# A change to a kernel

A Trainium2 kernel in Tile for eight cores. Each change is traced through the code before it is run; then its result is given, and at the end why.

## The inputs

From the reference program:

~~~python
D_MODEL = 1024
BATCH = 1
SEQ = 256
DEPTH = 2
GRID_W = 64
CTX_LEN = 256
N_MOD = 6
EPS = 1e-6
N_EVEN = (DEPTH + 1) // 2
N_ODD = DEPTH // 2
MLA_HEADS = 8
MLA_NOPE = 64
MLA_ROPE = 32
MLA_V = 64
MLA_Q_RANK = 256
MLA_KV_RANK = 128
MLA_SCALE = (MLA_NOPE + MLA_ROPE) ** -0.5
CONV_CH = 512
CONV_WIDTH = 31
AB_IN = MLA_Q_RANK + MLA_KV_RANK + MLA_ROPE + 2 * CONV_CH
AB_MIX = MLA_HEADS * MLA_V + CONV_CH
ROPE_BASE = 10000.0
Q_BLOCK = 128
HG_HEADS = 8
HG_DK = 128
HG_DV = D_MODEL // HG_HEADS
HG_F = HG_HEADS * HG_DK
HG_V = HG_HEADS * HG_DV
HG_IN = 3 * HG_F + 2 * HG_V
HG_CHUNK = 64
PEER_HEADS = 8
PEER_NKEYS = 128
PEER_EXPERTS = PEER_NKEYS * PEER_NKEYS
PEER_QDIM = 256
PEER_HALF = PEER_QDIM // 2
PEER_TOPK = 16
PEER_BLOCK = 128
kernel_name = 'hybrid_mla_conformer_hgrn2_peer_block'
_drawn_inputs = setup_float32
def setup_float32(seed: int = 0) -> dict:
    key = jax.random.key(0)
    ks = iter(jax.random.split(key, 32))
    def nrm(shape, scale):
        return jax.random.normal(next(ks), shape, jnp.float32) * scale
    def gain(shape):
        return 1.0 + nrm(shape, 0.02)
    d = D_MODEL
    return {
        'x': nrm((BATCH, SEQ, d), 1.0),
        'c': nrm((BATCH, d), 1.0),
        'ctx': nrm((BATCH, CTX_LEN, d), 1.0),
        'c_ctx': nrm((d,), 1.0),
        'ada_w': nrm((DEPTH, d, N_MOD * d), 0.5 * d ** -0.5),
        'ada_b': nrm((DEPTH, N_MOD * d), 0.02),
        'norm1_g': gain((DEPTH, d)),
        'norm2_g': gain((DEPTH, d)),
        'ab_w_in': nrm((N_EVEN, d, AB_IN), d ** -0.5),
        'mla_q_norm_g': gain((N_EVEN, MLA_Q_RANK)),
        'mla_w_uq': nrm((N_EVEN, MLA_Q_RANK, MLA_HEADS * (MLA_NOPE + MLA_ROPE)), MLA_Q_RANK ** -0.5),
        'mla_kv_norm_g': gain((N_EVEN, MLA_KV_RANK)),
        'mla_w_ukv': nrm((N_EVEN, MLA_KV_RANK, MLA_HEADS * (MLA_NOPE + MLA_V)), MLA_KV_RANK ** -0.5),
        'conv_w': nrm((N_EVEN, CONV_WIDTH, CONV_CH), CONV_WIDTH ** -0.5),
        'conv_b': nrm((N_EVEN, CONV_CH), 0.02),
        'conv_ln_g': gain((N_EVEN, CONV_CH)),
        'conv_ln_b': nrm((N_EVEN, CONV_CH), 0.02),
        'ab_w_out': nrm((N_EVEN, AB_MIX, d), AB_MIX ** -0.5),
        'hg_w_in': nrm((N_ODD, d, HG_IN), d ** -0.5),
        'hg_lower_bound': nrm((DEPTH, 2, HG_F), 0.1),
        'hg_norm_g': gain((N_ODD, HG_V)),
        'hg_w_out': nrm((N_ODD, HG_V, d), HG_V ** -0.5),
        'peer_w_q': nrm((DEPTH, d, PEER_HEADS * PEER_QDIM), d ** -0.5),
        'peer_sub_keys': nrm((DEPTH, PEER_HEADS, 2, PEER_NKEYS, PEER_HALF), PEER_HALF ** -0.5),
        'peer_u': nrm((DEPTH, PEER_EXPERTS, d), d ** -0.5),
        'peer_v': nrm((DEPTH, PEER_EXPERTS, d), 0.25),
        'final_norm_g': gain((d,)),
    }
def setup_float32(seed=0):
    import zlib
    import numpy as np
    out = dict(_drawn_inputs(seed))
    spreads = {}
    factors = {'ctx': 3.041,
     'norm1_g': 5.707,
     'norm2_g': 6.083,
     'mla_q_norm_g': 8.0,
     'mla_kv_norm_g': 8.0,
     'conv_b': 8.0,
     'conv_ln_g': 8.0,
     'conv_ln_b': 8.0,
     'hg_lower_bound': 3.781,
     'hg_norm_g': 8.0,
     'final_norm_g': 2.8}
    for name, (base, spread) in spreads.items():
        noise = np.random.default_rng([zlib.crc32(name.encode()), seed]).standard_normal(out[name].shape)
        drawn = base * np.exp(spread * noise) if base else spread * noise
        out[name] = __import__('jax').numpy.asarray(drawn.astype(out[name].dtype))
    for name, factor in factors.items():
        out[name] = (out[name] * factor).astype(out[name].dtype)
    return out
def setup_inputs():
    return {k: jnp.asarray(v).astype(jnp.bfloat16) for k, v in setup_float32(0).items()}
~~~

## The kernel

This version passes the check below. Parts that the changes do not touch are left out, as marked.

~~~python
from contextlib import nullcontext
import numpy as np
import concourse.bass as bass
import concourse.tile as tile
from concourse import mybir
AXES = ("core_a", "core_b", "hbm")
G8 = [list(range(8))]
BF = mybir.dt.bfloat16
F32 = mybir.dt.float32
U32 = mybir.dt.uint32
AF = mybir.ActivationFunctionType
ALU = mybir.AluOpType
AX = mybir.AxisListType
EPS = 1e-6
SCALE = 96 ** -0.5
def input_shard_spec():
    return {
        "ada_w": (None, None, AXES),
        "ada_b": (None, AXES),
        "hg_lower_bound": (None, None, AXES),
        "hg_norm_g": (None, AXES),
        "peer_u": (None, AXES, None),
        "peer_v": (None, AXES, None),
    }
# ... lines 25 to 38 left out
def kernel(tc, ins, outs):
# ... lines 40 to 42 left out
    V, S, PE, GP, SY = nc.vector, nc.scalar, nc.tensor, nc.gpsimd, nc.sync
# ... lines 44 to 53 left out
    with tc.sbuf_pool(name="sb", bufs=1) as sb, tc.psum_pool(name="ps", bufs=1) as ps:
        BASE = {"rowa", "rows", "cola", "identf", "identb", "ones", "epsc", "onec", "adaw", "RA", "RB", "RC", "cols", "csg", "cs", "mods0", "modg0",
                "mods1", "modg1", "modt0", "modt1", "xT", "io50", "skT", "Hg", "a10", "a11", "a20", "a21", "nsq", "nt",
                "rstd64", "rstd32", "E16", "mk8", "hmod", "lbd", "lb", "olb", "nolb", "sig2", "sig16"}
        phase, mark = {}, {}
        def enter(name):
            if "cm" in phase:
                phase["cm"].__exit__(None, None, None)
            phase["cm"] = tc.sbuf_pool(name=name, bufs=1, reuse_waits="tile")
            phase["sb"] = phase["cm"].__enter__()
        def leave():
            phase.pop("cm").__exit__(None, None, None)
        def T(shape, dt, name, bufs=1, tag=None):
            tag = tag or name
            pool = sb if tag in BASE else phase["sb"]
            return pool.tile(shape, dt, name=name, tag=tag, bufs=bufs)
        enter("m0")
        def P(shape, name, tag="mm", dt=F32):
            return ps.tile(shape, dt, name=name, tag=tag, bufs={"mm": 3, "st": 2, "tp": 1, "y": 2}[tag])
        def after(ins, first):
            tc.add_manual_dep(ins.ins, first.ins.name, mybir.DependencyInfo(mybir.DependencyClass.Sync, mybir.DependencyReason.DATA), reason="load order")
        class InOrder:
            def __init__(self, eng, key):
                self.eng, self.key = eng, key
            def __getattr__(self, name):
                def go(*a, **k):
                    with (tc.issue_after(mark[self.key].ins) if self.key in mark else nullcontext()):
                        mark[self.key] = getattr(self.eng, name)(*a, **k)
                    return mark[self.key]
                return go
        VP = InOrder(V, "vp")
        def bc(ap, shape):
            return ap.to_broadcast(shape)
        def exchange(*args, **kw):
            pool = lambda n=0: [i for i in nc.cur_bb.bb.instructions[n:] if i.engine == mark["pool"].ins.engine]
            n = len(nc.cur_bb.bb.instructions)
            exchange_(*args, **kw)
            if kw.get("stream") == "g" or "H1" in mark and kw.get("stream") is None:
                mark["xg"] = (nc.cur_bb, pool(n)[-1])
            if kw.get("stream") == "y" and mark["xg"][0] is nc.cur_bb:
                for i in pool(n):
                    tc.add_manual_dep(i, mark["xg"][1].name, mybir.DependencyInfo(mybir.DependencyClass.NoSync, mybir.DependencyReason.DATA), reason="order")
        def exchange_(dst, src, kind, pattern, stream=None, **kw):
            red = kind == "reduce"
            with tc.collective(replica_groups=G8, shared_outs=[dst], shared_ins=[src] if red else [], sems=1,
                               stream=stream) as cc:
                inc = cc.remote_dma_broadcast_einops(dst, src, remote_sem=cc.sems[0], **{kind: pattern}, **kw)
                cc.wait_inc(cc.sems[0], inc, acquire=[dst], acquire_for_writing=[src] if red else [])
        S.preload_act_table_set("natural_log_exp_and_others")
        def load_u(l, tag):
            U = T([128, 16, 1024], BF, f"U{l}", tag=tag)
            def load(lo, hi, first=None):
                for i in range(lo, hi):
                    for c in range(2):
                        d = SY.dma_start(out=U[:, i, c * 512:(c + 1) * 512], in_=ins["peer_u"][l, i * 128:(i + 1) * 128, c * 512:(c + 1) * 512])
                        if first is not None:
                            after(d, first)
            if l:
                load(0, 16)
                return U
            return U, load
        def u_transpose(U, i, tag, first, eng=None, behind=None):
            pu = P([128, 8, 128], "pu", tag, BF)
            with tc.issue_after(first.ins):
                for k in range(8):
                    PE.transpose(pu[:, k, :], U[:, i, k * 128:(k + 1) * 128], identb[:])
            if behind is None:
                (eng or S.copy)(U[:, i, :], pu[:].rearrange("p k e -> p (k e)"))
            else:
                with tc.issue_after(behind.ins):
                    (eng or S.copy)(U[:, i, :], pu[:].rearrange("p k e -> p (k e)"))
        identf = T([128, 128], F32, "identf")
        tc.keep_in_program_order(SY.dma_start(out=identf[:], in_=ident_t[:, :]))
        rowa = T([44, 128], BF, "rowa")
        rows = T([44, 128], BF, "rows")
        def rowload(eng, lo, n, src):
            return eng.dma_start(out=(rowa[lo:lo + n, :] if lo < 44 else rows[lo - 44:lo - 44 + n, :]), in_=src)
        rowload(S, 16, 8, ins["c"][:, :].rearrange("o (k p) -> (o k) p", p=128))
        rowload(S, 24, 8, ins["c_ctx"][:].rearrange("(k p) -> k p", p=128))
        tc.keep_in_program_order(rowload(SY, 32, 12, ins["ada_b"][:, :].rearrange("l (k p) -> (l k) p", p=128)))
        tc.keep_in_program_order(rowload(SY, 0, 16, ins["norm1_g"][:, :].rearrange("l (k p) -> (l k) p", p=128)))
        cw = T([31, 512], BF, "cw")
        S.dma_start(out=cw[:], in_=ins["conv_w"][0])
        def load_ada(l, first=None):
            w = T([128, 8, 768], BF, "adaw")
            for c in range(3):
                cs_ = slice(c * 256, (c + 1) * 256)
                d = SY.dma_start(out=w[:, :, cs_], in_=ins["ada_w"][l, :, cs_].rearrange("(k p) n -> p k n", p=128))
                if first is not None:
                    after(d, first)
            return w
        ada0 = load_ada(0)
        pids = nc.sync.partition_id()
        identb = T([128, 128], BF, "identb")
        V.tensor_copy(identb[:], identf[:])
        ones = T([128, 128], BF, "ones")
        V.memset(ones[:], 1.0)
        epsc = T([128, 1], F32, "epsc")
        V.memset(epsc[:], EPS)
        onec = T([128, 1], F32, "onec")
        V.memset(onec[:], 1.0)
        xw = T([128, 1024], BF, "xw")
        for part in range(3):
            for si, nm in enumerate(("x", "ctx")):
                src = ins[nm][0]
                b0 = si * 64
                if part == 0:
                    GP.dma_start(out=xw[b0 + 16:b0 + 48, :], in_=src[bass.ds(pid * 32, 32), :])
                elif part == 1:
                    GP.dma_start(out=xw[b0:b0 + 16, :], in_=src[bass.ds((pid * 32 + 240) % 256, 16), :])
                else:
                    GP.dma_start(out=xw[b0 + 48:b0 + 64, :], in_=src[bass.ds((pid * 32 + 32) % 256, 16), :])
        win = T([128, 8, 1440], BF, "win", tag="RC")
        for lo, hi in ((0, 416),):
            for k in range(0, 8, 2):
                SY.dma_start(out=win[:, k:k + 2, lo:hi], in_=ins["ab_w_in"][0, k * 128:(k + 2) * 128, lo:hi].rearrange("(k p) n -> p k n", p=128))
        wuq = T([128, 2, 768], BF, "wuq")
        for k in range(2):
            SY.dma_start(out=wuq[:, k, :], in_=ins["mla_w_uq"][0, k * 128:(k + 1) * 128, :])
        wukv = T([128, 8, 128], BF, "wukv")
        SY.dma_start(out=wukv[:], in_=ins["mla_w_ukv"][0].rearrange("p (h c) -> p h c", h=8))
        for lo, hi in ((928, 1440), (416, 928)):
            for k in range(8):
                SY.dma_start(out=win[:, k, lo:hi], in_=ins["ab_w_in"][0, k * 128:(k + 1) * 128, lo:hi])
        U0, more_u0 = load_u(0, "RB")
        more_u0(0, 12)
        cola = T([128, 44], F32, "cola")
        cols = T([128, 44], F32, "cols")
        def to_cols(src, dst, first=None):
            pr = P([128, 44], "pr", "tp", BF)
            PE.transpose(pr[:], src[:], identb[:44, :44])
            if first is None:
                V.tensor_copy(dst[:], pr[:])
            else:
                with tc.issue_after(first.ins):
                    V.tensor_copy(dst[:], pr[:])
        to_cols(rowa, cola)
        def sig_from(dst, src_ap, shape, name):
            t = T(shape, F32, name + "_t", tag="sig%d" % int(np.prod(shape[1:])))
            mark["syc"] = V.tensor_scalar(t[:], src_ap, -40.0, -1.0, ALU.max, ALU.mult)
            S.activation(t[:], t[:], AF.Exp)
            S.activation(t[:], t[:], AF.Ln, bias=onec[:])
            return S.activation(dst, t[:], AF.Exp, scale=-1.0)
# ... lines 197 to 211 left out
        rowload(S, 87, 1, ins["hg_norm_g"][:, :])
        pcw = P([128, 4, 32], "pcw", "tp", BF)
        for c in range(4):
            mark["pm"] = PE.transpose(pcw[:, c, :31], cw[:, c * 128:(c + 1) * 128], identb[:31, :31])
        cwT = T([128, 4, 31], F32, "cwT")
        with tc.issue_after(cslo.ins):
            V.tensor_copy(cwT[:], pcw[:, :, :31])
        def ada(l, w):
            pm = P([128, 6, 2, 2], "pm", "tp" if l else "st")
            with tc.issue_after(mark["pm"].ins):
                for c in range(6):
# ... lines 223 to 226 left out
            with tc.issue_after(mark["vd"].ins):
                V.tensor_tensor(mt[:], pm[:, :, 0, :], bc(cola[:, 32 + 6 * l:38 + 6 * l].unsqueeze(2), [128, 6, 2]), ALU.add)
                mark["mods"] = V.tensor_tensor(mm[:], mt[:], pm[:, :, 1, :], ALU.add)
            mg = T([128, 8, 6, 2], F32, f"modg{l}")
# ... lines 231 to 234 left out
        def diag_part(eng, c, t0, t1):
            def go():
                n = t1 - t0
                return eng.tensor_tensor(diag[:, c, t0:t1, :], bc(identb[:].unsqueeze(1), [128, n, 128]), bc(cwT[:, c, t0:t1].unsqueeze(2), [128, n, 128]), ALU.mult)
            return go
        vs = [diag_part(V, c, t0, min(t0 + 8, 31)) for c in range(2) for t0 in range(0, 31, 8)]
        gs_ = [diag_part(GP, c, t0, min(t0 + 4, 31)) for c in range(2, 4) for t0 in range(0, 31, 4)]
        dgs = [vs[:3], vs[3:6], vs[6:], gs_[:3], gs_[6:], gs_[3:6]]
        for d in dgs[0]:
# ... lines 244 to 251 left out
        GP.dma_start(out=edgec[:], in_=edge_t[bass.ds(pid, 1), :, :].rearrange("a p f -> (a p) f"))
        rope = T([96, 2, 64], F32, "rope")
        GP.dma_start(out=rope[:], in_=rope_t[bass.ds(pid, 1), :, :, :].rearrange("a p c f -> (a p) c f"))
# ... lines 255 to 264 left out
        for k in range(8):
            with tc.issue_after(mark["pml"].ins):
                PE.transpose(ptx[:, k, :], xw[:, k * 128:(k + 1) * 128], identb[:])
        for d in dgs[1][:2]:
            with tc.issue_after(xn_.ins):
# ... lines 270 to 278 left out
        def modcoef(modv, gain, mi, name):
            a = T([128, 8, 2], F32, name)
            mark["coef"] = V.scalar_tensor_tensor(a[:], modv[:, mi, :, :], 1.0, bc(gain.unsqueeze(2), [128, 8, 2]), ALU.add, ALU.mult)
            return a
        a10 = modcoef(mod0, cola[:, 0:8], 1, "a10")
# ... lines 284 to 288 left out
        def modulate(dst, hf, sl, n):
            ks = slice(hf * 4, hf * 4 + 4)
            V.tensor_tensor(dst, xnps[hf][:, :, :, sl], bc(a10[:, ks, :].unsqueeze(3), [128, 4, 2, n]), ALU.mult)
            return V.tensor_tensor(dst, dst, bc(mod0[:, 0, ks, :].unsqueeze(3), [128, 4, 2, n]), ALU.add)
        for hf in range(2):
            modulate(hx[:, hf * 4:hf * 4 + 4], hf, slice(16, 48), 32)
# ... lines 295 to 299 left out
        for hf in range(2):
            ks = slice(hf * 4, hf * 4 + 4)
            for e, sl in enumerate((slice(0, 16), slice(48, 64))):
                with tc.issue_after(mark["hlo"].ins):
                    mark["hh"] = modulate(hh_[:, ks, :, e, :], hf, sl, 16)
                S.copy(hT[:, ks, :, sl], hh_[:, ks, :, e, :])
        hparts = [hown, hlo[:]]
        wkr = T([128, 8, 2, 96], BF, "wkr")
        wqr = T([128, 2, 8, 2, 96], BF, "wqr")
        wuqr = wuq[:].rearrange("p k (h c) -> p k h c", h=8)
        def tripled(eng, dst, src, n):
            rs = []
            d0 = dst[:, :, 0, :].rearrange("p n (m c) -> p n m c", m=3)
            rs.append(eng(d0, bc(src.unsqueeze(2), [128, n, 3, 32])))
            for two in range(2):
                sw = dst[:, :, 0, 0:32].rearrange("p n (i two) -> p n i two", two=2)[:, :, :, 1 - two]
                for m in range(3):
                    rs.append(eng(dst[:, :, 1, m * 32:m * 32 + 32].rearrange("p n (i two) -> p n i two", two=2)[:, :, :, two], sw))
            return rs
        with tc.issue_after(mark["hT"].ins):
            tripled(S.copy, wkr, win[:, :, 384:416], 8)
        for k in range(2):
            mark["wqr"] = tripled(lambda o, i: tc.keep_in_program_order(GP.tensor_copy(o, i)), wqr[:, k], wuqr[:, k, :, 64:96], 8)[-1]
        for d in dgs[4]:
            with tc.issue_after(mark["wqr"].ins):
                d()
        for d in dgs[1][2:] + dgs[2][:1]:
            with tc.issue_after(mark["hh"].ins):
                d()
        puk = P([64, 8, 128], "puk", "y", BF)
        for h in range(8):
            with tc.issue_after(mark["pxn"].ins):
                PE.transpose(puk[:, h, :], wukv[:, h, 0:64], identb[:])
        wukT = T([64, 8, 128], BF, "wukT")
        with tc.issue_after(mark["hlo"].ins):
            V.tensor_copy(wukT[:], puk[:])
        def rstd_bcast(sqs, N, D, name, tag="st"):
            p = P([128, N], name + "_p", tag)
            for i, a in enumerate(sqs):
                mark["norm"] = PE.matmul(p[:], ones[:], a, start=i == 0, stop=i == len(sqs) - 1)
            r = T([128, N], F32, name, tag="rstd%d" % N, bufs=2)
            S.activation(r[:], p[:], AF.Ln, scale=1.0 / D, bias=epsc[:])
            mark["rstd"] = S.activation(r[:], r[:], AF.Exp, scale=-0.5)
            return r
        def split(src, hi, lo):
            V.tensor_copy(hi, src)
            mark["split"] = V.tensor_tensor(lo, src, hi, ALU.subtract)
        pl = P([128, 3, 2, 32], "pl", "mm")
        for c in (2, 0, 1):
            for k in range(16):
                PE.matmul(pl[:, c, :, :], win[:, k % 8, c * 128:(c + 1) * 128], hparts[k // 8][:, k % 8, :, :], start=k == 0, stop=k == 15)
        lsq = T([128, 3, 64], BF, "lsq")
        S.activation(lsq[:], pl[:].rearrange("p c s t -> p c (s t)"), AF.Square)
        rkv = rstd_bcast([lsq[:, 2, :]], 64, 128, "rkv")
        pkr = P([96, 2, 2, 32], "pkr", "st")
        for w in range(2):
            for k in range(16):
                with tc.issue_after(mark["norm"].ins):
                    lat_end = PE.matmul(pkr[:, w, :, :], wkr[:, k % 8, w, :], hparts[k // 8][:, k % 8, :, :], start=k == 0, stop=k == 15)
        lat = T([128, 3, 64], BF, "lat")
        V.memset(lat[:], 0.0)
        latf = T([128, 64], F32, "latf")
        V.scalar_tensor_tensor(latf[:], pl[:, 2, :, :].rearrange("p s t -> p (s t)"), cols[:, 26:27], rkv[:], ALU.mult, ALU.mult)
        split(latf[:], lat[:, 0, :], lat[:, 1, :])
        kra = T([96, 2, 64], F32, "kra")
        V.tensor_tensor(kra[:], pkr[:].rearrange("p w s t -> p w (s t)"), rope[:], ALU.mult)
        V.tensor_tensor(kra[:, 0, :], kra[:, 0, :], kra[:, 1, :], ALU.add)
        V.tensor_copy(lat[0:96, 2, :], kra[:, 0, :])
        V.tensor_tensor(lat[32:64, 2, :], kra[32:64, 0, :], lat[32:64, 2, :], ALU.subtract)
        wout = T([128, 8, 1024], BF, "wout")
        for k in (4, 5, 6, 7, 0, 1, 2, 3):
            d = SY.dma_start(out=wout[:, k, :], in_=ins["ab_w_out"][0, k * 128:(k + 1) * 128, :])
            after(d, lat_end)
        latg = T([128, 8, 3, 64], BF, "latg")
        exchange(latg[:].rearrange("p r a t -> p r (a t)"), lat[:].rearrange("p a t -> p (a t)"), "repeat", "R p f -> S p R f")
        rq = rstd_bcast([lsq[:, 0, :], lsq[:, 1, :]], 64, 256, "rq")
        cqf = T([128, 2, 64], F32, "cqf")
        cqn = T([128, 2, 2, 64], BF, "cqn")
        for c in range(2):
# ... lines 379 to 417 left out
        with tc.issue_after(mark['qn'].ins):
            V.tensor_tensor(qra[:], pqr[:], bc(rope[:, 0, :].unsqueeze(1), [96, 8, 64]), ALU.mult)
        V.tensor_tensor(qrb[:], pqw[:], bc(rope[:, 1, :].unsqueeze(1), [96, 8, 64]), ALU.mult)
        V.tensor_tensor(qra[:], qra[:], qrb[:], ALU.add)
        qr = T([96, 2, 8, 32], BF, "qr")
# ... lines 423 to 443 left out
        pcb = T([128, 2, 256], BF, "pcb")
        def softmax(src, i, dst, dstb):
            V.reduce_max(out=mx[:, i:i + 1], in_=src, axis=AX.X)
            V.tensor_scalar(mx[:, i:i + 1], mx[:, i:i + 1], -SCALE, None, ALU.mult)
            mark["pec"] = S.activation(dst, src, AF.Exp, scale=SCALE, bias=mx[:, i:i + 1], accum_out=sm[:, i:i + 1])
            V.reciprocal(sm[:, i:i + 1], sm[:, i:i + 1])
            V.tensor_scalar(dstb, dst, sm[:, i:i + 1], None, ALU.mult)
        def scores(dst, s_, g, nk):
            hs = slice(4 * g, 4 * g + 4)
            for n, (qi, ki) in enumerate(((0, 0), (0, 1), (1, 0))):
                mark["sc"] = PE.matmul(dst, qa[:, qi, s_, hs, :], latg[:, :, ki, 64 - nk:], start=n == 0, stop=n == 2)
                if n == 1:
                    PE.matmul(dst, qr[:, s_, hs, :], latg[0:96, :, 2, 64 - nk:], start=False, stop=False)
        pc = P([128, 4, 2, 32], "pc", "y")
        def conv(cs_, first):
            for c in cs_:
                for t in range(31):
                    with tc.issue_after(mark[first].ins):
                        mark["pc"] = PE.matmul(pc[:, c, :, :], diag[:, c, t, :], yg[:, c, :, t + 1:t + 33], start=t == 0, stop=t == 30)
# ... lines 463 to 469 left out
        for c in range(6):
            with tc.issue_after(mark['pc'].ins):
                PE.transpose(ptv[:, c, :], kst[:, c, :], identb[:])
        vt = T([128, 6, 128], BF, "vt")
        S.copy(vt[:], ptv[:])
        yc = T([128, 4, 64], F32, "yc")
        V.tensor_tensor(yc[:], pc[:].rearrange("p c s t -> p c (s t)"), bc(cols[:, 27:31].unsqueeze(2), [128, 4, 64]), ALU.add)
        ycb = T([128, 4, 64], BF, "ycb")
        V.tensor_copy(ycb[:], yc[:])
        pmu = P([128, 64], "pmu", "st")
        for c in range(4):
            PE.matmul(pmu[:], ones[:], ycb[:, c, :], start=c == 0, stop=c == 3)
        mu = T([128, 64], F32, "mu")
        S.activation(mu[:], pmu[:], AF.Copy, scale=1.0 / 512)
        V.tensor_tensor(yc[:], yc[:], bc(mu[:].unsqueeze(1), [128, 4, 64]), ALU.subtract)
        S.activation(ycb[:], yc[:], AF.Square)
        rln = rstd_bcast([ycb[:, c, :] for c in range(4)], 64, 512, "rln")
        V.tensor_tensor(yc[:], yc[:], bc(rln[:].unsqueeze(1), [128, 4, 64]), ALU.mult)
        mark["rln"] = mark["rstd"]
        for g in range(2):
            sc = P([128, 256], "sc", "mm")
# ... lines 491 to 493 left out
        for c in range(4):
            V.tensor_scalar(yc[:, c, :], yc[:, c, :], cols[:, 31 + c:32 + c], cols[:, 35 + c:36 + c], ALU.mult, ALU.add)
        sy = T([128, 4, 64], F32, "sy")
        mark["sy"] = sig_from(sy[:], yc[:], [128, 4, 64], "syy")
        ycv = T([128, 4, 64], BF, "ycv")
        mark["ycv"] = V.tensor_tensor(ycv[:], yc[:], sy[:], ALU.mult)
        pxT = T([128, 4, 256], BF, "pxT", tag="qn")
        pcT = T([128, 2, 256], BF, "pcT")
        ptp = P([128, 4, 256], "ptp", "y", BF)
        for g in range(2):
            for c in range(4):
                PE.transpose(ptp[:, c, g * 128:(g + 1) * 128], pxb[:, g, c * 128:(c + 1) * 128], identb[:])
        V.tensor_copy(pxT[:], ptp[:])
        ptq = P([128, 2, 256], "ptq", "y", BF)
        for g in range(2):
            for c in range(2):
                PE.transpose(ptq[:, c, g * 128:(g + 1) * 128], pcb[:, g, c * 128:(c + 1) * 128], identb[:])
        S.activation(pcT[:], ptq[:], AF.Copy)
        pol = P([128, 2, 256], "pol", "mm")
        for c in range(4):
            PE.matmul(pol[:, 0, :], vt[:, c, :], pxT[:, c, :], start=c == 0, stop=c == 3)
        for c in range(2):
            mark["pol"] = PE.matmul(pol[:, 1, :], vt[:, 4 + c, :], pcT[:, c, :], start=c == 0, stop=c == 1)
        ol = T([128, 2, 8, 32], BF, "ol")
        V.tensor_copy(ol[:].rearrange("p s h t -> p s (h t)"), pol[:])
        po = P([128, 4, 2, 32], "po", "mm")
        for h in range(8):
            mark["po"] = PE.matmul(po[(h % 2) * 64:(h % 2) * 64 + 64, h // 2, :, :], wukv[:, h, 64:128], ol[:, :, h, :], start=True, stop=True)
        oh = T([128, 4, 64], BF, "oh")
        V.tensor_copy(oh[:], po[:].rearrange("p h s t -> p h (s t)"))
        py = P([128, 8, 2, 32], "py", "mm")
        for f in range(8):
            pf = py[:, f, :, :].rearrange("p s t -> p (s t)")
            for c in range(4):
                PE.matmul(pf, wout[:, 4 + c, f * 128:(f + 1) * 128], ycv[:, c, :], start=c == 0, stop=False)
            for h in range(4):
                mark["py"] = PE.matmul(pf, wout[:, h, f * 128:(f + 1) * 128], oh[:, h, :], start=False, stop=h == 3)
        tmp = T([128, 8, 2, 32], F32, "tmpx", tag="qrb")
        V.tensor_tensor(tmp[:], py[:], bc(mod0[:, 2, :, :].unsqueeze(3), [128, 8, 2, 32]), ALU.mult)
        V.tensor_tensor(xT[:], xT[:], tmp[:], ALU.add)
        io50 = T([128, 50, 16], BF, "io50")
        mark["pool"] = GP.iota(io50[:], [[1, 50], [0, 16]], base=0, channel_multiplier=0, allow_small_or_imprecise_dtypes=True)
        def load_wq(l, tag):
            wq = T([128, 8, 2048], BF, f"wq{l}", tag=tag)
            for hf in range(2):
                for k in range(8):
                    for c in range(2):
                        lo = hf * 1024 + c * 512
                        SY.dma_start(out=wq[:, k, lo:lo + 512], in_=ins["peer_w_q"][l, k * 128:(k + 1) * 128, lo:lo + 512])
            return wq
        def load_sk(l):
            sk = T([128, 16, 128], BF, f"sk{l}", tag="sk")
            for h in range(0, 8, 2):
                SY.dma_start(out=sk[:, 2 * h:2 * h + 4, :], in_=ins["peer_sub_keys"][l, h:h + 2].rearrange("h c k d -> k (h c) d"))
            return sk
        def make_skT(l, sk):
            skT = T([128, 16, 128], BF, f"skT{l}", tag="skT")
            for g in range(2):
                psk = P([128, 8, 128], "psk", "tp" if l == 0 else "y", BF)
                for c in range(8):
                    PE.transpose(psk[:, c, :], sk[:, g * 8 + c, :], identb[:])
                (S.copy if g else V.tensor_copy)(skT[:, g * 8:g * 8 + 8, :], psk[:])
            return skT
        def load_v(l, first):
            Vt = T([128, 16, 1024], BF, f"V{l}", tag="RA")
            for i in range(16):
                for c in range(2):
                    d = SY.dma_start(out=Vt[:, i, c * 512:(c + 1) * 512], in_=ins["peer_v"][l, i * 128:(i + 1) * 128, c * 512:(c + 1) * 512])
                    after(d, first)
            return Vt
        sk0 = load_sk(0)
        wq0 = load_wq(0, "RC")
        def early(n, behind):
            for i in range(n[0], n[1]):
                e = i % 2
                u_transpose(U0, i, ("st", "tp", "y", "st", "y")[i % 5], mark["pc"], V.tensor_copy if e else None, mark[behind[e]])
        early((0, 1), ("rln", "ycv"))
        early((1, 4), ("sy", "ycv"))
        with tc.issue_after(mark["ycv"].ins), tc.issue_after(mark["sy"].ins), tc.issue_after(mark["po"].ins):
            skT0 = make_skT(0, sk0)
        early((4, 6), ("sy", "ycv"))
        def norm_mod(x_ap, ntok, A, B, name, seqs, mid=None, mid2=None):
            sq = T([128, 8, ntok], BF, name + "sq", tag="nsq")
            mark["h20sq"] = S.activation(sq[:].rearrange("p k (s t) -> p k s t", s=seqs), x_ap, AF.Square)
            if mid:
                mark["mid"] = mid()
            r = rstd_bcast([sq[:, k, :] for k in range(8)], ntok, 1024, name + "r")
            t = T([128, 8, seqs, 32], F32, name + "t", tag="nt")
            V.tensor_tensor(t[:], x_ap, bc(A.unsqueeze(3), [128, 8, seqs, 32]), ALU.mult)
            if mid2:
                mid2()
            h = T([128, 8, seqs, 32], BF, name, tag="hmod")
            rb = bc(r[:].rearrange("p (s t) -> p s t", s=seqs).unsqueeze(1), [128, 8, seqs, 32])
            if B is not None:
                V.tensor_tensor(t[:], t[:], rb, ALU.mult)
                mark["norm2"] = mark["h"] = V.tensor_tensor(h[:], t[:], bc(B.unsqueeze(3), [128, 8, seqs, 32]), ALU.add)
            else:
                V.tensor_tensor(h[:], t[:], rb, ALU.mult)
            return h
        def peer(l, seqs, modv, wq, skT, UT, Vt=None, hook=None, hook2=None, hook0=None, hook3=None, hook4=None, late={}):
            iot = T([128, 128, 16], BF, "iot")
            GP.iota(iot[:], [[1, 128], [0, 16]], base=0, channel_multiplier=0, allow_small_or_imprecise_dtypes=True)
            Tn = 32 * seqs
            a2 = modcoef(modv, cols[:, 8 * l:8 * l + 8], 4, f"a2{l}")
            h2 = norm_mod(xT[:, :, 0:seqs, :], Tn, a2[:, :, 0:seqs], modv[:, 3, :, 0:seqs], f"h2{l}", seqs)
            if seqs == 2:
                mid_u0()
            with tc.issue_after(mark["rstd"].ins):
                tc.keep_in_program_order(S.preload_act_table_set("gelu_and_others"))
            if hook0:
                with tc.issue_after(mark["h"].ins):
                    hook0()
            H = T([128, 8, 8, Tn], BF, f"H{l}", tag="Hg")
# ... lines 607 to 611 left out
            else:
                qT = T([128, 4, 2, 2, 2, 32], BF, f"qT{l}", tag="qT")
                GP.memset(qT[:], 0.0)
            for g in range(2):
                pq = P([128, 8, Tn], "pq", "mm")
                if g and hook4:
                    mark["pq0"] = mark["pq"]
                    hook4()
# ... lines 620 to 629 left out
            def scores_of(s_):
                if not halves:
# ... lines 632 to 634 left out
                    for a in range(4):
                        for c in range(2):
                            for r in range(2):
                                PE.matmul(p[a * 32:(a + 1) * 32, 0, c, :], qT[:, a, r, c, s_, :], skT[:, (2 * a + r) * 2 + c, :], start=r == 0, stop=r == 1)
                    return p
                p = P([128, 2, 2, 128], "psc", "y")
                for hh in range(2):
                    for h4 in range(4):
                        for c in range(2):
                            hc = (hh * 4 + h4) * 2 + c
                            PE.matmul(p[h4 * 32:(h4 + 1) * 32, hh, c, :], qT[:, hc, s_ * 32:(s_ + 1) * 32], skT[:, hc, :], start=True, stop=True)
                return p[:]
            pscs = [scores_of(s_) for s_ in range(2)]
# ... lines 648 to 650 left out
            def keys(s_, cs_=(0, 1)):
                o = sels[s_]
                if cs_ == (1,):
                    return keys_of(s_, o.vx, o.ix, cs_)
                o.eg = eg = T([128, 2, nh, 16], F32, "eg", bufs=2)
                vx = T([128, nh, 2, 2, 16], F32, "vx", bufs=2)
                ix = T([128, nh, 2, 16], U32, "ix", bufs=2)
                o.vx, o.ix = vx, ix
                keys_of(s_, vx, ix, cs_)
            def keys_of(s_, vx, ix, cs_):
                for hh in range(nh):
                    for cs in ([(c,) for c in cs_] if halves else [cs_]):
                        src = {c: pscs[s_][:, hh, c, :] for c in cs}
                        s2 = {c: T([128, 128], F32, "s2", bufs=1 if halves else 2) for c in cs}
                        for c in cs:
                            VP.max(vx[:, hh, c, 0, 0:8], src[c])
                        for c in cs:
                            VP.match_replace(s2[c][:], vx[:, hh, c, 0, 0:8], src[c], -3.0e38)
                        for c in cs:
                            VP.max_index(ix[:, hh, c, 0:8], vx[:, hh, c, 0, 0:8], src[c])
# ... lines 671 to 742 left out
            def fin(s_):
                o = sels[s_]
                eg, eqs, th = o.eg, o.eqs, o.th
                VP.tensor_scalar(th[:, 2, :, :], th[:, 1, :, :], -1.0, 1.0, ALU.mult, ALU.add)
                VP.reciprocal(th[:, 2, :, :], th[:, 2, :, :])
                VP.scalar_tensor_tensor(th[:, 1, :, :], th[:, 1, :, :], 1.0, th[:, 2, :, :], ALU.add, ALU.mult)
                hm = T([128, 2, 2, 8], F32, "hm", bufs=2)
                VP.tensor_reduce(hm[:, 0, 0:nh, 0], th[:, 1, :, :], AX.X, ALU.add)
                VP.reciprocal(hm[:, 1, 0:nh, 0], hm[:, 0, 0:nh, 0])
                VP.tensor_tensor(eg[:, 1, :, :], th[:, 1, :, :], bc(hm[:, 1, 0:nh, 0:1], [128, nh, 16]), ALU.mult)
                for hh in range(nh):
                    VP.tensor_reduce(eg[:, 0, hh, :], eqs[hh][:].rearrange("p c k -> p k c"), AX.X, ALU.add)
            def indices(dst_i, dst_j, ids, shape):
                fi = T([128] + shape, F32, "fi", bufs=2)
                VP.tensor_scalar(fi[:], ids, 1.0 / 128, -0.498, ALU.mult, ALU.add)
                VP.tensor_scalar(fi[:], fi[:], 12582912.0, -12582912.0, ALU.add, ALU.add)
                VP.tensor_copy(dst_i, fi[:])
                VP.scalar_tensor_tensor(dst_j, fi[:], -128.0, ids, ALU.mult, ALU.add)
            def index(s_):
                o = sels[s_]
                eg = o.eg
                egT = T([128, 2, 32], F32, "egT", bufs=2)
                VP.transpose(egT[:].rearrange("p c t -> p (c t)"), eg[:].rearrange("p c h s -> p (c h s)"))
                o.ij = ij = T([128, 3, 32], BF, "ij", bufs=2)
                indices(ij[:, 0, :], ij[:, 1, :], egT[:, 0, :], [32])
                VP.tensor_copy(ij[:, 2, :], egT[:, 1, :])
# ... lines 769 to 772 left out
                def hot(eng, o, x, t, n, op=ALU.is_equal):
                    ts = slice(t, t + n)
                    eng.tensor_tensor(o[:, :, ts], (iot if op == ALU.is_equal else o)[:, :, ts], bc(ij[:, x, c0 + t:c0 + t + n].unsqueeze(1), [128, 128, n]), op)
# ... lines 776 to 809 left out
            def gemm1():
                for i in range(16):
                    pz = P([128, 8, Tn], "pz", "mm")
                    for k in range(8):
                        pzs.append(PE.matmul(pz[:], UT[:, i, k * 128:(k + 1) * 128], H[:, :, k, :], start=k == 0, stop=k == 7))
                    if i in late:
                        late[i]()
                    if i == 0 and hook:
                        mark["pz"] = pzs[0]
                        mark["v"] = hook()
                    mark["pzend"] = pzs[-1]
                    gelus.append(S.activation(act[:, i, :, :], pz[:], AF.Gelu))
            pys = []
            def mult(p, Gr, eng, lo=0, hi=16):
                ap = act[:, :, :, p * 16:p * 16 + 16]
                for i in range(lo, hi, 4):
                    r = eng.tensor_tensor(ap[:, i:i + 4], ap[:, i:i + 4], Gr[:].rearrange("p r i t -> p i r t")[:, i:i + 4], ALU.mult)
                return r
# ... lines 828 to 844 left out
            def send(p, pYs):
                Ys = T([128, 8, 8, 16], BF, "Ys", bufs=2)
                pZ = pYs[2]
                for g, pY in enumerate(pYs[:2]):
                    dst = Ys[:, :, g * 4:(g + 1) * 4, :].rearrange("p s k t -> p k s t")
                    src = pY[:].rearrange("p k (s t) -> p k s t", s=8)
                    if g % 2 and pZ is not None:
                        S.activation(dst[:, 0:3], src[:, 0:3], AF.Copy)
                        with tc.issue_after(mark["vs"].ins):
                            V.tensor_copy(dst[:, 3], pZ[:, 0, :].rearrange("p (s t) -> p s t", s=8))
                    elif g % 2 and not (halves and p == 0):
                        with tc.issue_after(mark["vs"].ins):
                            V.tensor_copy(dst, src)
                    else:
                        S.activation(dst, src, AF.Copy)
                last = halves and p == 3
                Yr = T([128, 8, 16], BF, "Yr", bufs=1 if last else 2, tag="nsq" if last else None)
                exchange(Yr[:].rearrange("p k t -> p (k t)"), Ys[:].rearrange("p s k t -> p s (k t)"), "reduce", "R p S f -> S p f", stream="y", op=ALU.add)
                yt = T([128, 8, 16], F32, "yt", bufs=1 if last else 2, tag="nt" if last else None)
                xs = xT[:, :, p // 2, (p % 2) * 16:(p % 2) * 16 + 16]
                def add():
                    V.tensor_tensor(yt[:], Yr[:], bc(modv[:, 5, :, p // 2].unsqueeze(2), [128, 8, 16]), ALU.mult)
                    mark["xadd"] = V.tensor_tensor(xs, xs, yt[:], ALU.add)
                if last:
# ... lines 869 to 872 left out
            def go(*ps):
                for p in ps:
                    send(p, gemm2(p))
            if halves:
                with tc.high_priority(400):
# ... lines 878 to 883 left out
                    fin(1), index(1)
                    oh = onehots(2)
                Vt = mark["v"]
                mark["pm"] = pzs[31]
                hook2()
                go(0)
                def placed(k, oh, pitch=8):
                    def part(qs):
                        def go_():
                            with tc.high_priority(300):
                                r["G"] = expand(oh, pys[-1], qs, r.get("G"))
                        return go_
                    r = {}
                    return r, {k: part((0, 1)), k + pitch: part((2,)), k + 2 * pitch: part((3,))}
                with tc.high_priority(300):
                    oh3 = onehots(3)
                r2, at2 = placed(160, oh)
                r3, at3 = placed(212, oh3)
                a = gemm2(1, {**at2, **at3})
# ... lines 903 to 908 left out
                mark["vs"] = mark["xadd"]
                def early():
                    with tc.issue_after(mark["pY"].ins):
                        hook3()
                    mark["pG"] = mark["norm"]
                    mark["vs"] = mark["norm2"]
                a = gemm2(3, {440: early})
                send(3, a)
            else:
                with tc.high_priority(400):
# ... lines 919 to 921 left out
                    mark["vs"] = mult(0, g0, VP, 8, 16)
                    at = {"oh": onehots(1)}
                def part(qs):
                    def go_():
                        with tc.high_priority(300):
                            at["G"] = expand(at["oh"], pys[-1], qs, at.get("G"))
                    return go_
                a = gemm2(0, {52: part((0, 1)), 62: part((2, 3))})
                g1 = at["G"]
                mark["vs"] = mult(1, g1, VP)
                send(0, a)
                a = gemm2(1)
                tc.keep_in_program_order(S.preload_act_table_set("natural_log_exp_and_others"))
                send(1, a)
        enter("p0")
        nx = {}
        def prefetch():
            v = load_v(0, mark["pz"])
            nx["u"] = load_u(1, "RC")
            return v
        def hold_u0(i, tag, first):
            pu = P([128, 8, 128], "pu", tag, BF)
            with tc.issue_after(first.ins):
                for k in range(8):
                    PE.transpose(pu[:, k, :], U0[:, i, k * 128:(k + 1) * 128], identb[:])
            return i, pu
        def mid_u0():
            ps_ = [hold_u0(i, t, mark["py"]) for i, t in ((6, "y"), (7, "y"), (8, "tp"))]
            for n, (i, pu) in enumerate(ps_):
                with tc.issue_after(mark["h20sq"].ins if n < 2 else mark["rstd"].ins):
                    (V.tensor_copy if n < 2 else S.copy)(U0[:, i, :], pu[:].rearrange("p k e -> p (k e)"))
        def rest_u():
            for i in range(9, 12):
                e = i % 2
                u_transpose(U0, i, "st" if e else "tp", mark["norm"], None if e else V.tensor_copy, mark["rstd" if e else "h"])
        def last_loads():
            more_u0(12, 16, mark["pq0"])
            nx["ada1"] = load_ada(1, mark["pq0"])
        def late_u0(i):
            def go_():
                u_transpose(U0, i, "tp", mark["pzend"], V.tensor_copy if i % 2 else None)
            return go_
        def next_mod():
            nx["mod"] = ada(1, nx["ada1"])
            nx["hw"] = T([128, 8, 5, 128], BF, "hw", tag="adaw")
            for g in range(5):
                after(SY.dma_start(out=nx["hw"][:, :, g, :], in_=ins["hg_w_in"][0].rearrange("(k p) (g h c) -> p k g h c", p=128, g=5, h=8)[:, :, g, bass.ds(pids, 1), :].rearrange("p k h c -> p k (h c)")), mark["pzend"])
        H1, lbt = {}, {}
        def norm_1(s_, mid=None, mid2=None):
            h1 = norm_mod(xT[:, :, s_:s_ + 1, :], 32, nx["a11"][:, :, s_:s_ + 1], nx["mod"][:, 0, :, s_:s_ + 1], f"h1{s_}", 1, mid, mid2)
            H1[s_] = mark["H1"][:, s_]
            exchange(H1[s_].rearrange("p r k t -> p r (k t)"), h1[:, :, 0, :].rearrange("p k t -> p (k t)"), "repeat", "R p f -> S p R f")
            return mark.pop("mid", None)
        def norm_x():
            tc.keep_in_program_order(S.preload_act_table_set("natural_log_exp_and_others"))
            mark["H1"] = T([128, 2, 8, 8, 32], BF, "H1", tag="Hg")
            nx["a11"] = modcoef(nx["mod"], cola[:, 8:16], 1, "a11")
            norm_1(0)
            lbd = T([128, 2], F32, "lbd")
            with tc.issue_after(mark["norm2"].ins):
                V.tensor_tensor(lbd[:], cols[:, 41:43], cols[:, 39:41], ALU.subtract)
            lbt["lb"] = lb = T([128, 2], F32, "lb")
            sig_from(lb[:], lbd[:], [128, 2], "lbs")
            lbt["olb"] = olb = T([128, 2], F32, "olb")
            V.tensor_scalar(olb[:], lb[:], -1.0, 1.0, ALU.mult, ALU.add)
            lbt["nolb"] = nolb = T([128, 2], F32, "nolb")
            V.tensor_scalar(nolb[:], lb[:], 1.0, None, ALU.subtract)
        peer(0, 2, mod0, wq0, skT0, U0, hook=prefetch, hook2=next_mod, hook0=rest_u, hook3=norm_x, hook4=last_loads, late={3: late_u0(12), 5: late_u0(13), 7: late_u0(14), 8: late_u0(15)})
        mod1, hw = nx["mod"], nx["hw"]
        lb, olb, nolb = lbt["lb"], lbt["olb"], lbt["nolb"]
# ... lines 992 to 995 left out
        scm = T([128, 512], F32, "scm")
        GP.memset(scm[:], 1.0)
        GP.memset(scm[:, 256:512].rearrange("p (c t) -> p c t", t=64)[:, :, 0:1], 0.0)
        zero = T([128, 128], BF, "zero")
        GP.memset(zero[:], 0.0)
        lf = T([128, 2, 512], F32, "lf")
        kf = T([128, 2, 512], F32, "kf")
# ... lines 1003 to 1006 left out
        V_, S_ = V, S
        V, S = InOrder(V, "vo"), InOrder(S, "so")
        def hproj(g, s_, name):
            p = P([128, 8, 32], name, "mm")
            for k in range(8):
                mark[name] = PE.matmul(p[:], hw[:, k, g, :], H1[s_][:, :, k, :], start=k == 0, stop=k == 7)
            return p[:].rearrange("p r t -> p (r t)")
        def gates_start(ze, d):
            S.activation(ze[:, d, :], ze[:, d, :], AF.Exp)
            S.activation(ze[:, d, :], ze[:, d, :], AF.Ln, bias=onec[:])
            S.activation(ze[:, d, :], ze[:, d, :], AF.Exp, scale=-1.0)
        def gates_log(s_, ze, d):
            cs = slice(256 - 256 * s_, 512 - 256 * s_)
            S.activation(lf[:, d, cs], ze[:, d, :], AF.Ln, scale=olb[:, d:d + 1], bias=lb[:, d:d + 1])
            GP.tensor_scalar(kf[:, d, cs], ze[:, d, :], nolb[:, d:d + 1], olb[:, d:d + 1], ALU.mult, ALU.add)
        def sum_of(s_, d):
            cs = slice(256 - 256 * s_, 512 - 256 * s_)
            way = slice(511, 255, -1) if d and not s_ else cs
            V.tensor_tensor_scan(cum[:, d, way], scm[:, cs], lf[:, d, way], 0.0, ALU.mult, ALU.add)
        def values(vp, eng):
            vfm = T([128, 256], BF, "vfm", bufs=2)
            eng(vfm[:], vp)
            pvi = P([128, 2, 128], "pvi", "y", BF)
            for tl in range(2):
                PE.transpose(pvi[:, tl, :], vfm[:, tl * 128:(tl + 1) * 128], identb[:])
            return pvi
        def transposed(s_, d, eng):
            pko = P([128, 2, 128], "pko", "y", BF)
            for tl in range(2):
                lo = 256 - 256 * s_ + tl * 128
                PE.transpose(pko[:, tl, :], kout[:, d, lo:lo + 128], identb[:])
            eng(ko[:, d, 2 - 2 * s_:4 - 2 * s_, :], pko[:])
        qs = T([128, 256], F32, "qs")
# ... lines 1040 to 1045 left out
        at = T([128, 2, 2, 128], F32, "at")
# ... lines 1047 to 1051 left out
        def weigh(d):
            en[d] = T([128, 256], F32, "en", bufs=2)
            bsrc = cum[:, d, 256:512]
            S.activation(en[d][:], bsrc, AF.Exp, scale=-1.0)
            S.activation(decay[:, d, :], ch(bsrc)[:, :, 63 if d == 0 else 0], AF.Exp)
        def keyed(d):
            V.tensor_tensor(kin[:, d, :], en[d][:], kf[:, d, 256:512], ALU.mult)
            V.tensor_tensor(ch(kout[:, d, 256:512]), ch(kin[:, d, :]), bc(decay[:, d, :].unsqueeze(2), [128, 4, 64]), ALU.mult)
# ... lines 1060 to 1091 left out
        PE_, PE, zpc = PE, InOrder(PE, "pe"), []
# ... lines 1093 to 1116 left out
        S.activation(z[0], z[0], AF.Ln, bias=onec[:])
        S.activation(gs[:], gp_, AF.Copy)
        GP.tensor_scalar(sg[:], gs[:], -40.0, -1.0, ALU.max, ALU.mult)
        S.activation(z[0], z[0], AF.Exp, scale=-1.0)
        S.activation(z[1], z[1], AF.Exp)
        gates_log(1, ze, 0)
        S.activation(z[1], z[1], AF.Ln, bias=onec[:])
        S.activation(z[1], z[1], AF.Exp, scale=-1.0)
        gates_log(1, ze, 1)
        def state(n, d):
            a, b = orders[d][n], orders[d][n + 1]
            if n == 0:
                V.tensor_copy(st[:, d, b, :], where[d, a])
            else:
                V.scalar_tensor_tensor((stb if n == 2 else st)[:, d, b, :], st[:, d, a, :], decay[:, d, a:a + 1], where[d, a], ALU.mult, ALU.add)
# ... lines 1132 to 1135 left out
        def attn(d):
            V.tensor_tensor(at[:, d, :, :], pAs[d][:], bc(msk[:, d, :].unsqueeze(1), [128, 2, 128]), ALU.mult)
# ... lines 1138 to 1193 left out
        PE = PE_
# ... lines 1195 to 1202 left out
        def later(lo, hi, behind, tag="y"):
            for i in range(lo, hi):
                u_transpose(nx["u"], i, tag, mark[behind], V.tensor_copy if i % 2 else None)
# ... lines 1206 to 1215 left out
        V, S = V_, S_
# ... lines 1217 to 1222 left out
        def hold(i, tag, first):
            held[i] = pu = P([128, 8, 128], "pu", tag, BF)
            with tc.issue_after(first.ins):
                for k in range(8):
                    PE.transpose(pu[:, k, :], nx["u"][:, i, k * 128:(k + 1) * 128], identb[:])
# ... lines 1228 to 1232 left out
        def some_u():
            hold(8, "st", mark["norm"])
            hold(9, "mm", mark["norm"])
            for i in (3, 7, 8, 9):
                e = i in (7, 9)
                with tc.issue_after(mark["h" if e else "rstd"].ins):
                    (V.tensor_copy if e else S.copy)(nx["u"][:, i, :], held[i][:].rearrange("p k e -> p (k e)"))
        def more_u(lo, hi, behind="pzend"):
            def go_():
                for i in range(lo, hi):
                    u_transpose(nx["u"], i, "tp", mark[behind])
            return go_
# ... lines 1245 to 1270 left out
~~~

## The check

Each version is built for the chip and then run in the instruction-level simulator with its race detector on. The run must end, and the outputs must be finite and agree with the reference within bounds. A version can fail by a data race, a semaphore race, a deadlock, NaN or inf, wrong values, a read of memory that it has not written, or a refusal by the build. The simulator fills memory that was never written with NaN and refuses most reads of bytes that still belong to an earlier tile. Tile gives a tile its slot at its first write; tiles of one tag take their slots in the order in which the code first writes them, while other ready work may be reordered; a deadlock over slots is found when the kernel is built. The race detector takes semaphore waits and drains, with what follows from them, as order. Queue order serves between TensorE's matmuls and transposes, except in the row-tile case below; on another engine it does not order a compute instruction's write after an earlier compute instruction's read, whatever the distance. It also counts as data races, when nothing orders them, two engines on one PSUM bank and 32-partition quadrant, reads included; two matmuls from different row tiles of one tiling mode into one bank and quadrant; and two Pool instructions in which different Q7 cores both read or both write the same 16 partitions, the cores being counted from each operand's start partition. A wait on an engine's compute instruction covers its earlier compute instructions. Most reads of SBUF or PSUM bytes last written under another tensor's name are refused, padding included.

## Change 1, to the kernel above

~~~diff
--- before.py
+++ after.py
@@ -348,7 +348,7 @@
         for c in (2, 0, 1):
             for k in range(16):
                 PE.matmul(pl[:, c, :, :], win[:, k % 8, c * 128:(c + 1) * 128], hparts[k // 8][:, k % 8, :, :], start=k == 0, stop=k == 15)
-        lsq = T([128, 3, 64], BF, "lsq")
+        lsq = T([128, 3, 64], BF, "lsq", tag="lsq")
         S.activation(lsq[:], pl[:].rearrange("p c s t -> p c (s t)"), AF.Square)
         rkv = rstd_bcast([lsq[:, 2, :]], 64, 128, "rkv")
         pkr = P([96, 2, 2, 32], "pkr", "st")
@@ -520,14 +520,17 @@
         for h in range(8):
             mark["po"] = PE.matmul(po[(h % 2) * 64:(h % 2) * 64 + 64, h // 2, :, :], wukv[:, h, 64:128], ol[:, :, h, :], start=True, stop=True)
         oh = T([128, 4, 64], BF, "oh")
-        V.tensor_copy(oh[:], po[:].rearrange("p h s t -> p h (s t)"))
+        mark["oh"] = V.tensor_copy(oh[:], po[:].rearrange("p h s t -> p h (s t)"))
+        nil = T([128, 192], BF, "nil", tag="lsq")
+        GP.memset(nil[:], 0.0)
         py = P([128, 8, 2, 32], "py", "mm")
-        for f in range(8):
-            pf = py[:, f, :, :].rearrange("p s t -> p (s t)")
-            for c in range(4):
-                PE.matmul(pf, wout[:, 4 + c, f * 128:(f + 1) * 128], ycv[:, c, :], start=c == 0, stop=False)
-            for h in range(4):
-                mark["py"] = PE.matmul(pf, wout[:, h, f * 128:(f + 1) * 128], oh[:, h, :], start=False, stop=h == 3)
+        with tc.issue_after(mark["pol"].ins):
+            PE.matmul(py[:].rearrange("p f s t -> p (f s t)"), nil[:, 0:128], bc(ones[:].unsqueeze(1), [128, 4, 128]), start=True, stop=False)
+        for half, src in ((4, ycv), (0, oh)):
+            for f in range(8):
+                pf = py[:, f, :, :].rearrange("p s t -> p (s t)")
+                for c in range(4):
+                    mark["py"] = PE.matmul(pf, wout[:, half + c, f * 128:(f + 1) * 128], src[:, c, :], start=False, stop=half == 0 and f == 7 and c == 3)
         tmp = T([128, 8, 2, 32], F32, "tmpx", tag="qrb")
         V.tensor_tensor(tmp[:], py[:], bc(mod0[:, 2, :, :].unsqueeze(3), [128, 8, 2, 32]), ALU.mult)
         V.tensor_tensor(xT[:], xT[:], tmp[:], ALU.add)
@@ -549,7 +552,7 @@
         def make_skT(l, sk):
             skT = T([128, 16, 128], BF, f"skT{l}", tag="skT")
             for g in range(2):
-                psk = P([128, 8, 128], "psk", "tp" if l == 0 else "y", BF)
+                psk = P([128, 8, 128], "psk", "y", BF)
                 for c in range(8):
                     PE.transpose(psk[:, c, :], sk[:, g * 8 + c, :], identb[:])
                 (S.copy if g else V.tensor_copy)(skT[:, g * 8:g * 8 + 8, :], psk[:])
@@ -567,11 +570,8 @@
             for i in range(n[0], n[1]):
                 e = i % 2
                 u_transpose(U0, i, ("st", "tp", "y", "st", "y")[i % 5], mark["pc"], V.tensor_copy if e else None, mark[behind[e]])
-        early((0, 1), ("rln", "ycv"))
-        early((1, 4), ("sy", "ycv"))
-        with tc.issue_after(mark["ycv"].ins), tc.issue_after(mark["sy"].ins), tc.issue_after(mark["po"].ins):
-            skT0 = make_skT(0, sk0)
-        early((4, 6), ("sy", "ycv"))
+        early((0, 1), ("rln", "oh"))
+        early((1, 6), ("sy", "oh"))
         def norm_mod(x_ap, ntok, A, B, name, seqs, mid=None, mid2=None):
             sq = T([128, 8, ntok], BF, name + "sq", tag="nsq")
             mark["h20sq"] = S.activation(sq[:].rearrange("p k (s t) -> p k s t", s=seqs), x_ap, AF.Square)
@@ -946,17 +946,25 @@
                     PE.transpose(pu[:, k, :], U0[:, i, k * 128:(k + 1) * 128], identb[:])
             return i, pu
         def mid_u0():
-            ps_ = [hold_u0(i, t, mark["py"]) for i, t in ((6, "y"), (7, "y"), (8, "tp"))]
-            for n, (i, pu) in enumerate(ps_):
-                with tc.issue_after(mark["h20sq"].ins if n < 2 else mark["rstd"].ins):
-                    (V.tensor_copy if n < 2 else S.copy)(U0[:, i, :], pu[:].rearrange("p k e -> p (k e)"))
+            i, pu = hold_u0(6, "y", mark["py"])
+            psks = [P([128, 8, 128], "psk", t, BF) for t in ("tp", "y")]
+            for g, psk in enumerate(psks):
+                for c in range(8):
+                    with tc.issue_after(mark["py"].ins):
+                        PE.transpose(psk[:, c, :], sk0[:, g * 8 + c, :], identb[:])
+            with tc.issue_after(mark["h20sq"].ins):
+                V.tensor_copy(U0[:, i, :], pu[:].rearrange("p k e -> p (k e)"))
+                V.tensor_copy(skT0[:, 0:8, :], psks[0][:])
+            with tc.issue_after(mark["rstd"].ins):
+                S.copy(skT0[:, 8:16, :], psks[1][:])
         def rest_u():
-            for i in range(9, 12):
+            for i in range(7, 12):
                 e = i % 2
                 u_transpose(U0, i, "st" if e else "tp", mark["norm"], None if e else V.tensor_copy, mark["rstd" if e else "h"])
         def last_loads():
             more_u0(12, 16, mark["pq0"])
             nx["ada1"] = load_ada(1, mark["pq0"])
+        skT0 = T([128, 16, 128], BF, "skT0", tag="skT")
         def late_u0(i):
             def go_():
                 u_transpose(U0, i, "tp", mark["pzend"], V.tensor_copy if i % 2 else None)
~~~

### Trace

1. The diff, hunk by hunk.
 - `lsq` gets an explicit `tag="lsq"`, which was already its default tag.
 - The output projection gains `mark["oh"]`, a tile `nil` [128,192] BF on tag `lsq`, a GpSimd memset and an opening matmul into all of `py`. The old nest becomes a `ycv` half and then an `oh` half.
 - `make_skT` always uses PSUM tag `y`.
 - The `make_skT(0, sk0)` call and its three `issue_after` blocks go, and `early` now runs over (0,1) and (1,6) behind `oh`.
 - `mid_u0` transposes U0 block 6 and the sixteen blocks of `sk0`. `rest_u` covers 7..11. `skT0` is made after `last_loads`.

2. `nil` and the slot of `lsq`. `lsq` is 3*64*2 = 384 bytes and `nil` is 192*2 = 384 bytes, so the slot does not grow. The visible readers of `lsq` are the `rkv` and `rq` matmuls, both earlier in the code. `nil` is first written by `GP.memset(nil[:], 0.0)`, which covers all 192 columns, and that write takes the slot once those readers are done. The matmul reads `nil[:, 0:128]` under the name that wrote it. GpSimd writes SBUF only here. This closes.

3. Shape and legality of the opening matmul. The stationary operand is [128,128] bf16. The moving operand is `ones` broadcast to [128,4,128], 512 columns with a zero step in the middle dimension. The output is 8*2*32 = 512 fp32, exactly 2 KiB, one bank. `nil` is zero and `ones` is 1.0, so the product is 0 everywhere.

4. Accumulation in `py`. Question: can a later `start=False` matmul overwrite instead of adding? The Trainium skill says a `first_mm` matmul clears the bank's bits and then sets those of its own outputs. Here it names every column and all 128 partitions, so all bits are set over zeros.
 - First trip: half 4, f=0, c=0 adds `wout[:, 4, 0:128]` times `ycv[:, 0, :]` into 64 columns.
 - Middle: half 4, f=7, c=3 reads `wout[:, 7, 896:1024]`.
 - Last: half 0, f=7, c=3 reads `wout[:, 3, 896:1024]` with `oh[:, 3, :]` and carries `stop`.
 The pairs (4+c with `ycv`, h with `oh`) are the former ones, 64 products in all, and no second `start` touches the bank. The sum is right.

5. Slots of tag `mm` (3 buffers). The code order is `pol`, `po`, `py`. The opening matmul is the first write of `py`, behind `pol`. `po` waits for `ol`, copied from `pol`; neither needs `py`. No cycle arises.

6. `early`. With i = 0..5 the tags are st, tp, y, st, y, st. Odd i copies on VectorE behind `oh`, even i on ScalarE behind `rln` or `sy`. `oh` depends on `po`, which needs none of these banks. The third `st` tile (i=5) needs the slot of an earlier one, such as i=0, whose ScalarE copy waits only for `rln`. This closes.

7. PSUM in `mid_u0`. The tags are y (block 6), tp (first `psk`) and y (second `psk`), against 2 and 1 buffers; that is the former footprint. Each `psk` is 8*128*2 = 2048 bytes, one bank. The copies write `skT0[:, 0:8]` and `skT0[:, 8:16]`, covering all 16 blocks before `scores_of` reads them. `rest_u` puts 7, 9, 11 on `st` and 8, 10 on `tp`. U0 coverage is 0..5, 6, 7..11, 12..15, with no block missed or done twice.

8. Names. `mid_u0` is a closure and uses `skT0` at call time; the tile is made before `peer(0, 2, mod0, wq0, skT0, U0, ...)`. Tag `skT` is in `BASE`, so that tile lives in the outer pool `sb`.

9. Lifetime of `sk0`, the moved read. `load_sk` makes it with `T([128, 16, 128], BF, f"sk{l}", tag="sk")`. `T` picks `pool = sb if tag in BASE else phase["sb"]`. `BASE` lists `"skT"` but not `"sk"`. At `sk0 = load_sk(0)` the open phase is `m0`, so `sk0` is a tile of pool `m0`.
 The old read was in `make_skT(0, sk0)`, before `enter("p0")`. The new read is `PE.transpose(psk[:, c, :], sk0[:, g * 8 + c, :], identb[:])` inside `mid_u0`, which `peer` calls by `if seqs == 2: mid_u0()`.

10. Is `m0` still open there? `enter("p0")` stands before `def prefetch()`, and `enter` begins with `phase["cm"].__exit__(None, None, None)`. `peer(0, ...)` is called after that. So on every schedule the sixteen transposes are traced against a tile whose pool has been closed, with `p0` opened after it. This is plain code order, not timing.

11. Do other printed reads cross that boundary? `U0` (RB), `wq0` (RC), `xT`, `mod0`, `cols`, `cola`, `identb` and `io50` are all in `BASE`. The list appears to hold what must outlive a phase, and `sk0` is the tile found outside it.

12. What follows from the closed pool? Its space is given back at exit, and `p0` tiles such as `iot` (128*16*2 = 4096 bytes) are made from it, `iot` even before `mid_u0` in code order. Either Tile refuses an access to a released tile while the kernel is built, or the read reaches bytes that may belong to a `p0` tile. If release instead waited for every accessor, late ones included, the transposes need no `p0` tile, so no cycle would form and the version could run. The Trainium skill does not say which holds.

13. Weighing. The zero-opened accumulation, the slot reuse and the PSUM tags all close. The one fault found is the use of `sk0` after `m0` is closed, and it is certain in code order. The likeliest first symptom is a builder refusal of the access to a released tile; a refused read of reused bytes comes next. A pass remains possible if Tile extends the lifetime. The forecast is a build refusal.

Verdict before the run: the build refuses it (chance of passing: 27 in 100).

### Result

The version passed the check.

## Why change 1 passed

A near version was refused by the build:

~~~text
ValueError: Not enough space for pool "m0" with 76.125 kb per partition, max_allocated=0 in MemoryType.SB. There was 75.9375 kb per partition left
Pool allocated at kernel.py:63
~~~

From that version to this one:

~~~diff
--- before.py
+++ after.py
@@ -149,6 +149,4 @@
         ones = T([128, 128], BF, "ones")
         V.memset(ones[:], 1.0)
-        nil = T([128, 128], BF, "nil")
-        V.memset(nil[:], 0.0)
         epsc = T([128, 1], F32, "epsc")
         V.memset(epsc[:], EPS)
@@ -351,5 +349,5 @@
             for k in range(16):
                 PE.matmul(pl[:, c, :, :], win[:, k % 8, c * 128:(c + 1) * 128], hparts[k // 8][:, k % 8, :, :], start=k == 0, stop=k == 15)
-        lsq = T([128, 3, 64], BF, "lsq")
+        lsq = T([128, 3, 64], BF, "lsq", tag="lsq")
         S.activation(lsq[:], pl[:].rearrange("p c s t -> p c (s t)"), AF.Square)
         rkv = rstd_bcast([lsq[:, 2, :]], 64, 128, "rkv")
@@ -524,12 +522,14 @@
         oh = T([128, 4, 64], BF, "oh")
         mark["oh"] = V.tensor_copy(oh[:], po[:].rearrange("p h s t -> p h (s t)"))
+        nil = T([128, 192], BF, "nil", tag="lsq")
+        GP.memset(nil[:], 0.0)
         py = P([128, 8, 2, 32], "py", "mm")
         with tc.issue_after(mark["pol"].ins):
-            PE.matmul(py[:].rearrange("p f s t -> p (f s t)"), nil[:], bc(ones[:].unsqueeze(1), [128, 4, 128]), start=True, stop=False)
+            PE.matmul(py[:].rearrange("p f s t -> p (f s t)"), nil[:, 0:128], bc(ones[:].unsqueeze(1), [128, 4, 128]), start=True, stop=False)
         for half, src in ((4, ycv), (0, oh)):
             for f in range(8):
                 pf = py[:, f, :, :].rearrange("p s t -> p (s t)")
                 for c in range(4):
-                    mark["py"] = PE.matmul(pf, wout[:, half + c, f * 128:(f + 1) * 128], src[:, c, :], start=False, stop=half == 0 and c == 3)
+                    mark["py"] = PE.matmul(pf, wout[:, half + c, f * 128:(f + 1) * 128], src[:, c, :], start=False, stop=half == 0 and f == 7 and c == 3)
         tmp = T([128, 8, 2, 32], F32, "tmpx", tag="qrb")
         V.tensor_tensor(tmp[:], py[:], bc(mod0[:, 2, :, :].unsqueeze(3), [128, 8, 2, 32]), ALU.mult)
~~~

Space in pool `m0` is where it could most easily have broken. The near version wrote `nil = T([128, 128], BF, "nil")`. `"nil"` is not in `BASE`, so it added 128*2 = 256 bytes per partition to `m0`. The message gives 76.125 KiB asked and 75.9375 left: 192 bytes too many. Without those 256 bytes the request is 75.875 KiB, 64 bytes under. Here `nil = T([128, 192], BF, "nil", tag="lsq")` takes the slot of `lsq`: 192*2 = 3*64*2 = 384 bytes, so no growth. The deciding rule, that a pool must fit the space left, comes from the message; that equal tags share a slot sized to the largest is Tile's.

The sum is sound too. The opening matmul writes zero over all 512 columns and 128 partitions with `start=True`; by the Trainium skill's PSUM page that clears the bank's bits and sets those columns, so the later `start=False` matmuls add.

The late read of `sk0` builds and runs. Likely reason: a tile's release depends on all its accessors, the transposes in `mid_u0` included, so a `p0` tile on those bytes waits, and those transposes need no `p0` tile. No message shows where the `p0` tiles lie.

On a chip. No chip run of this version is shown, and a pass in the simulator leaves that open.

The trace in hindsight. Steps 9 and 10 are true as code order: `sk0` is a tile of `m0`, and the transposes are traced after `m0` has been exited. Step 12 went too far where it said flatly that the space is given back at exit, and step 13 went wrong where it called the late read of `sk0` a fault and ranked a build refusal first. That a traced read after the exit is refused was assumed, not checked. The pool is opened with `reuse_waits="tile"`, which points to per-tile waits on reuse, and a release depends on all accessors. Step 12 named this possibility and found no cycle; step 13 then gave it too little weight. Step 11's suggestion that `BASE` holds whatever must outlive a phase does not make `sk0` a fault: the run shows that a tile outside `BASE` can be read after its pool's exit.

Step 2 did compute 384 against 384 bytes, which is what closes the real risk, but did not say that `m0` is nearly full. Steps 3 to 8 hold on recount: 512 fp32 in one bank, 64 accumulating matmuls, `U0` blocks 0..15 each done once.

To carry over. When a small tile is added to a nearly full Tile pool, compare its bytes with those of the tag it shares. When a read moves past a pool's exit, check whether reuse waits for the tile's accessors and whether that wait could close a cycle before calling it a fault.
